# A change to a kernel

A Trainium2 kernel in raw Bass. Each change is traced through the code before it is run; then its result is given, and at the end why.

## The inputs

From the reference program:

~~~python
D_MODEL = 1024
BATCH = 1
SEQ = 512
DEPTH = 1
N_MEM = 256
D_MIX = D_MODEL
D_HYENA = D_MIX // 2
HYENA_GROUPS = 8
HYENA_ORDER = 2
D_MLSTM = D_MIX - D_HYENA
MLSTM_HEADS = 4
MLSTM_HEAD_DIM = D_MLSTM // MLSTM_HEADS
MLSTM_CHUNK = 64
FILTER_BANDS = 16
FILTER_EMB = 1 + 2 * FILTER_BANDS
FILTER_HIDDEN = 64
FILTER_DIRS = 2
FILTER_CH = HYENA_ORDER * FILTER_DIRS * D_HYENA
FILTER_OUT_SCALE = 0.05
DECAY_TARGET = 1e-2
SHORT_DECAY_PCT = 0.3
LONG_DECAY_PCT = 1.5
XATTN_HEADS = 4
XATTN_HEAD_DIM = D_MODEL // XATTN_HEADS
D_FF = 4 * D_MODEL
EPS = 1e-6
HY_COLS = (HYENA_ORDER + 1) * D_HYENA
ML_QK_COLS = 2 * D_MLSTM
ML_GATE_COLS = 4 * MLSTM_HEADS
D_IN_PROJ = HY_COLS + ML_QK_COLS + 2 * D_MLSTM + ML_GATE_COLS
CHUNK = 64
CONV_WIDTH = D_MODEL
CONV_GROUPS = 16
CONV_K = 3
LRU_WIDTH = D_MODEL
LRU_HEADS = 16
LRU_HEAD_DIM = LRU_WIDTH // LRU_HEADS
LRU_CONV_K = 4
LRU_C = 8.0
D_FF_2 = ((-(-8 * D_MODEL // 3)) + 255) // 256 * 256
RMS_EPS = 1e-6
def setup_inputs(seed=0):
    out = dict(first_inputs(seed))
    for name, value in second_inputs(seed + 1).items():
        if name != "x":
            out[name + "_2"] = value
    return out
def setup_inputs(seed=0):
    import zlib
    import numpy as np
    out = dict(_drawn_inputs(seed))
    spreads = {}
    factors = {'hy_filt_freq1': 8.0,
     'hy_filt_freq2': 8.0,
     'hy_norm_g': 4.124,
     'ml_conv_b': 4.245,
     'ml_norm_g': 3.862,
     'norm_x_g': 8.0,
     'norm_mem_g': 8.0,
     'norm_ff_g': 2.793,
     'lru_ba_2': 24.096,
     'lru_bx_2': 8.0,
     'gate_bias_2': 8.0,
     'ln2_g_2': 4.804}
    for name, (base, spread) in spreads.items():
        noise = np.random.default_rng([zlib.crc32(name.encode()), seed]).standard_normal(out[name].shape)
        drawn = base * np.exp(spread * noise) if base else spread * noise
        out[name] = jnp.asarray(drawn.astype(out[name].dtype))
    for name, factor in factors.items():
        out[name] = (out[name] * factor).astype(out[name].dtype)
    return out
~~~

## The kernel

This version passes the check below. Parts that the changes do not touch are left out, as marked.

~~~python
import math
from contextlib import ExitStack
import numpy as np
import concourse.bass as bass
from concourse import mybir
F32 = mybir.dt.float32
F32R = mybir.dt.float32r
ALU = mybir.AluOpType
ACT = mybir.ActivationFunctionType
AX = mybir.AxisListType
# ... lines 11 to 23 stand in the diff
S_VO = S_SPEC + N_SPEC
S_QK = S_VO + N_VO
S_GATE = S_QK + N_QK
S_Z = S_GATE + N_GATE
S_HY = S_Z + N_Z
S_WOUT = S_HY + 2 * N_HY
# ... lines 30 to 36 left out
N_STRIPS = S_FFN + N_FFN
E_SPEC = N_KV
E_VO = E_SPEC + N_SPEC
E_QK = E_VO + N_VO
E_GATE = E_QK + N_QK
E_Z = E_GATE + N_GATE
E_HY = E_Z + N_Z
E_WOUT = E_HY + 8
E_WQ = E_WOUT + N_SQ
E_XO = E_WQ + N_SQ
E_FF = E_XO + N_SQ
E_IN = E_FF + N_FF
# ... lines 49 to 55 stand in the diff
BLOCKS_FIRST = 3 * KT
FFN_CHUNKS = (8, 8, 6)
COLUMNS = (("mix_g", 8), ("tc0", 12), ("tc1", 12), ("tc2", 12), ("tcb", 12), ("qc0", 8), ("qc1", 8), ("qc2", 8),
           ("qcb", 8), ("gate_b", 4), ("x_g", 8), ("mem_g", 8), ("ff_g", 8), ("fin_g", 8), ("ln1_g", 8),
           ("ca0", 8), ("ca1", 8), ("ca2", 8), ("cb0", 8), ("cb1", 8), ("cb2", 8), ("cb3", 8), ("cbb", 8),
           ("ba", 8), ("bx", 8), ("lam", 8), ("gba", 8), ("gbb", 8), ("ln2_g", 8), ("fin2_g", 8),
           ("hy_g", 4), ("ml_g", 4), ("fb1", 1), ("fr1", 1), ("fb2", 1), ("fr2", 1), ("not0", 4))
# ... lines 63 to 69 left out
KB = 1024
# ... lines 71 to 75 left out
class Chain:
    def __init__(self, eng, sem):
        self.eng, self.sem, self.n, self.off = eng, sem, 0, 0
    def add(self, ins):
        ins.then_inc(self.sem, 1)
        self.n += 1
    def sync(self):
        self.eng.wait_ge(self.sem, self.off + self.n)
# ... lines 84 to 101 left out
def build(nc, A, out):
    ctx = ExitStack()
    with ctx:
        def at(name, cols, offset, dt=F32):
            return nc.alloc_sbuf_tensor_at("m_" + name, [P, cols], dt, offset=SBUF0 + offset)
        def sem(name):
            return ctx.enter_context(nc.semaphore(name))
        raw = at("raw", RING * STRIP, 0)
        w_lo = at("w_lo", RING * STRIP, 0, F32R)
        w_hi = at("w_hi", RING * STRIP, 16 * KB, F32R)
        h = at("h", KT * T, 96 * KB)
        XH = at("XH", KT * T, 64 * KB, F32R)
        XL = at("XL", KT * T, 80 * KB, F32R)
# ... lines 115 to 131 left out
        cbuf = at("cbuf", 2 * T, 188 * KB + 128)
        czA = at("czA", T, 46 * KB)
        pbuf = at("pbuf", T + 2, 192 * KB + 5632)
        W = at("W", 2 * 10 * P, 32 * KB)
        gM = at("gM", 2 * T, 42 * KB)
        gF = at("gF", 2 * T, 32 * KB)
        gA = at("gA", 2 * T, 36 * KB)
        gE = at("gE", 2 * T, 108 * KB)
        gX = at("gX", 2 * T, 112 * KB)
        gY = at("gY", 2 * T, 116 * KB)
        sel = at("sel", 4 * P, 192 * KB + 3584)
        ZH = at("ZH", TT * T, 136 * KB + 128, F32R)
        ZL = at("ZL", TT * T, 144 * KB + 128, F32R)
        QH = at("QH", 4 * T, 120 * KB, F32R)
        QL = at("QL", 4 * T, 128 * KB, F32R)
        skip = at("skip", 2 * T, 192 * KB + 3584)
        ftmp = at("ftmp", 2 * T, 188 * KB + 128)
        memf = at("memf", KT * MEM, 152 * KB)
        mem_sq = at("mem_sq", KT * MEM, 64 * KB)
        NH = at("NH", KT * MEM, 160 * KB, F32R)
        NL = at("NL", KT * MEM, 168 * KB, F32R)
        K = at("K", KT * MEM, 48 * KB)
        V = at("V", 2 * D, 56 * KB)
        Q = at("Q", KT * T, 136 * KB)
        PR = at("PR", 2 * TT * MEM, 112 * KB)
        PT = at("PT", 2 * T, 120 * KB)
# ... lines 158 to 177 left out
        s0 = at("s0", T, small + 9760)
        s1 = at("s1", T, small + 11808)
        acc = at("acc", T, small + 13856)
        misc = at("misc", 80, small + 15904)
        def col(name, k=0, rows=P):
            return const[0:rows, COL[name] + k:COL[name] + k + 1]
        def dcol(name, k):
            return const[:, bass.ds(k + COL[name], 1)]
        ps = ctx.enter_context(nc.psum_tensor("ps", [P, 8, T], F32))
        def tile(buf, k):
            return buf[:, k * T:(k + 1) * T]
# ... lines 189 to 193 left out
        def f(ap):
            return ap.bitcast(F32)
        landed = [sem(f"landed{i}") for i in range(RING)]
        hi_ready = sem("hi_ready")
        lo_ready = sem("lo_ready")
        pe_done = sem("pe_done")
# ... lines 200 to 228 left out
        z_conv = sem("z_conv")
# ... lines 230 to 243 left out
        m_out = sem("m_out")
        m_outused = sem("m_outused")
        n_inv = sem("n_inv")
        n_root = sem("n_root")
        y_ready = sem("y_ready")
# ... lines 249 to 254 stand in the diff
        mem_sqr = sem("mem_sqr")
        mem_col = sem("mem_col")
        s_done = sem("s_done")
        s_max = sem("s_max")
        s_exp = sem("s_exp")
# ... lines 260 to 282 left out
        def causal(n):
            d, j = n // TT % 2, n % TT
            return slice(0, (j + 1) * P) if d else slice(j * P, T)
        def weights(n, tt=None):
            d, j, r = n // TT % 2, n % TT, causal(n)
            at0 = P * (10 + j * (j + 1) // 2) if d else P * (TT * j - j * (j - 1) // 2)
            if tt is None:
                return W[:, at0:at0 + r.stop - r.start]
# ... lines 291 to 293 left out
        def _(sp):
# ... lines 295 to 298 left out
            full, rest = divmod(N_STRIPS - RING, RING)
            with sp.Fori(0, full) as i:
                for u in range(RING):
                    sp.wait_ge(pe_done, i * RING + u + 1)
# ... lines 303 to 305 left out
            for u in range(rest):
                n = RING + full * RING + u
                sp.wait_ge(pe_done, n - RING + 1)
# ... lines 309 to 314 left out
        def _(pool):
            def low(slot):
                c = slice(slot * STRIP, (slot + 1) * STRIP)
                nc.gpsimd.tensor_tensor(w_lo[:, c], raw[:, c], f(w_hi[:, c]), ALU.subtract).then_inc(lo_ready, 1)
            full, rest = divmod(N_STRIPS, RING)
            with pool.Fori(0, full) as i:
                for u in range(RING):
                    pool.wait_ge(hi_ready, i * RING + u + 1)
                    low(u)
            for u in range(rest):
                pool.wait_ge(hi_ready, full * RING + u + 1)
                low(u)
        @block.tensor
        def _(pe):
            def three(dst, slot, k, xh, xl, first, last):
                c = slice(slot * STRIP + k * P, slot * STRIP + (k + 1) * P)
                pe.matmul(dst, w_hi[:, c], xh, start=first, stop=False)
                pe.matmul(dst, w_hi[:, c], xl, start=False, stop=False)
                return pe.matmul(dst, w_lo[:, c], xh, start=False, stop=last)
            def strip(n, slot, bank, xh, xl, kt=KT, taken=None, needs=None, counts=None, width=T):
# ... lines 335 to 339 left out
                for k in range(kt):
                    if counts is not None:
                        pe.wait_ge(counts[0], counts[1] + (k + 1))
                    mm = three(ps[:, bank, 0:width], slot, k, xh[:, k * width:(k + 1) * width],
                               xl[:, k * width:(k + 1) * width], k == 0, k == kt - 1)
                mm.then_inc(pe_done, 1)
# ... lines 346 to 355 left out
            for n in range(N_KV):
# ... lines 357 to 359 left out
                elif n % 2:
# ... lines 361 to 365 left out
                    for mt in range(2):
                        for k in range(KT):
# ... lines 368 to 371 left out
                            mm = pe.matmul(dst, NL[:, a], both[0][:, :, k, :], start=False, stop=(k == KT - 1))
                    mm.then_inc(pe_done, 2)
                if n == 0:
                    pe.wait_ge(mem_sqr, 1)
                    for k in range(KT):
                        mm = pe.matmul(ps[:, 7, 0:MEM], ones, mem_sq[:, k * MEM:(k + 1) * MEM],
                                       start=(k == 0), stop=(k == KT - 1))
                    mm.then_inc(norm_all, 1)
# ... lines 380 to 382 left out
                if n == 3:
                    pe.wait_ge(norm_rstd, 1)
                    for mt in range(2):
                        mm = pe.matmul(ps[:, 6, mt:mt + 1], rstd[0:1, mt * P:(mt + 1) * P], ones[0:1, 0:1],
                                       start=True, stop=True)
                    mm.then_inc(mem_col, 1)
                if n in TAPS_AFTER:
# ... lines 390 to 396 left out
                    for g in range(4):
                        mm = pe.matmul(ps[:, 4 + g, :], hid[0:64, tt * P:(tt + 1) * P],
                                       w3[0:64, g * T:(g + 1) * T], start=True, stop=True)
                    mm.then_inc(f_tap, 1)
            pe.wait_ge(evac, E_SPEC)
            pe.wait_ge(f_pair, 2 * TT)
            for s in range(N_SPEC):
# ... lines 404 to 407 left out
                for part in range(2 if s < 4 else 1):
                    for o in range(2):
                        for k in range(TT):
                            mm = three(ps[:, (s % 2) * 4 + part * 2 + o, :], n % RING, part * TT + k,
                                       tap(part, 0, o * TT + k), tap(part, 1, o * TT + k), k == 0, k == TT - 1)
                mm.then_inc(pe_done, 1)
# ... lines 414 to 416 left out
            def transposed(bank, b):
                for tt in range(TT):
                    mm = pe.transpose(ps[:, bank, tt * P:(tt + 1) * P], cbuf[:, b * T + tt * P:b * T + (tt + 1) * P],
# ... lines 420 to 433 left out
            def z_turn(m):
                pe.wait_ge(z_conv, m + 1)
                if m:
                    pe.wait_ge(z_kept, m)
                else:
                    pe.wait_ge(vo_kept, N_VO)
                transposed(4, 0).then_inc(z_turned, 1)
            def blocks(first, end):
                for b in range(first, end):
# ... lines 443 to 449 left out
                    mm = three(ps[:, 2 + m % 2, :], n % RING, k, tile(XH, k), tile(XL, k), k == 0, k == KT - 1)
                    if k == KT - 1:
                        mm.then_inc(pe_done, 1)
            blocks(0, BLOCKS_FIRST)
            pe.wait_ge(g_rows, 1)
            for q, src in enumerate((gA, gE)):
                if q:
                    pe.wait_ge(g_em, 1)
                for d in range(2):
                    for tt in range(TT):
                        c = q * 32 + (d * TT + tt) * 4
                        mm = pe.transpose(ps[:, 7, c:c + 4], src[0:4, d * T + tt * P:d * T + (tt + 1) * P],
                                          ident[0:4, 0:4])
            mm.then_inc(g_cols, 1)
            pe.wait_ge(qk_free, N_QK + 2)
# ... lines 465 to 471 left out
            def outputs(unit):
# ... lines 473 to 478 left out
                for tt in range(TT):
                    js = range(tt, TT) if d else range(tt + 1)
                    for j in js:
                        v = (hd * TT + j) * (P + 1)
                        mm = pe.matmul(ps[:, 6 + tt // 2, (tt % 2) * 256:(tt % 2) * 256 + P + 1],
                                       weights(unit * TT + j, tt), VX[:, v:v + P + 1],
                                       start=(j == js[0]), stop=(j == js[-1]))
                mm.then_inc(m_out, 1)
# ... lines 487 to 499 left out
            z_turn(N_Z - 1)
            outputs(7)
            def back(first, tiles, count0):
                for q in range(4):
                    b = 6 + q % 2
                    if q >= 2:
                        pe.wait_ge(mixed, count0 + q - 1)
                    for tt in range(TT):
                        c = (first + q) * T + tt * P
# ... lines 509 to 543 stand in the diff
            pe.wait_ge(ld_h, 16)
            square(S_WOUT, E_WOUT, XH, XL, N_SQ)
            norm(2)
            square(S_WQ, E_WQ, YH, YL, N_SQ, (x_ready, KT))
            def scores(hd):
                if hd >= 2:
                    pe.wait_ge(s_exp, TT * (hd - 1))
                for tt in range(TT):
                    for dt in range(2):
                        c = 2 * hd + dt
                        mm = pe.matmul(ps[:, (hd % 2) * 6 + tt // 2, (tt % 2) * MEM:(tt % 2 + 1) * MEM],
                                       Q[:, c * T + tt * P:c * T + (tt + 1) * P], K[:, c * MEM:(c + 1) * MEM],
                                       start=(dt == 0), stop=(dt == 1))
                    mm.then_inc(s_done, 1)
            pe.wait_ge(evac, E_XO)
            scores(0)
            for hd in range(4):
# ... lines 561 to 565 left out
                for mt in range(2):
                    for tt in range(TT):
                        c = (hd % 2) * TT * MEM + tt * MEM + mt * P
                        mm = pe.transpose(ps[:, 2 + mt, tt * P:(tt + 1) * P], PR[:, c:c + P], ident)
                mm.then_inc(s_t, 1)
# ... lines 571 to 573 left out
                for dt in range(2):
                    for mt in range(2):
                        c = mt * D + (2 * hd + dt) * P
                        mm = pe.matmul(ps[:, 4 + dt, :], V[:, c:c + P], PT[:, mt * T:(mt + 1) * T],
                                       start=(mt == 0), stop=(mt == 1))
                    mm.then_inc(s_o, 1)
# ... lines 580 to 592 left out
            with pe.Fori(0, 4) as i:
                for v in range(2):
                    for u in range(6):
# ... lines 596 to 604 left out
                        for g in range(2):
                            mm = three(ps[:, 4 + g, :], s, g, uH[:], uL[:], True, True)
                        mm.then_inc(pe_done, 1)
# ... lines 608 to 627 left out
        def _(act):
# ... lines 629 to 639 left out
            def root(n, dst=rstd):
                act.wait_ge(norm_inv, n + 1)
                c = slice(0, MEM if n == 0 else T)
                act.activation(dst[:, c], s0[:, c], ACT.Sqrt).then_inc(norm_rstd, 1)
# ... lines 644 to 666 left out
            for q in range(2 * TT):
                tt, o = divmod(q, 2)
                act.wait_ge(f_sd, q + 1)
                for kind in range(2):
                    ins = act.activation(tap(kind, 0, o * TT + tt), tile(sd[q % 2], kind), ACT.Copy)
                    if kind:
                        ins.then_inc(f_hi, 1)
                    else:
                        ins.then_inc(achain, 1)
# ... lines 676 to 681 left out
            for s in range(N_SPEC):
                ahead(S_SPEC + s)
                act.wait_ge(pe_done, S_SPEC + s + 1)
                for part in range(2 if s < 4 else 1):
                    for o in range(2):
                        dst = HB[:, o * T:(o + 1) * T] if s == 4 else tile((Hc, Hs)[part], o * TT + s)
                        ins = act.activation(dst, ps[:, (s % 2) * 4 + part * 2 + o, :], ACT.Copy)
                        if o == 1 and (part == 1 or s == 4):
                            ins.then_inc(evac, 1)
                        else:
                            ins.then_inc(achain, 1)
# ... lines 693 to 711 left out
            act.wait_ge(qk_free, N_QK + 2)
# ... lines 713 to 738 left out
            act.wait_ge(z_conv, N_Z)
            act.wait_ge(m_row, 8)
            act.dma_start(skip[:], A["skip"]).then_inc(ld_skip, 16)
# ... lines 742 to 744 left out
            act.activation(misc[:, 0:16], misc[:, 16:32], ACT.Sqrt).then_inc(n_root, 1)
# ... lines 746 to 748 left out
            act.activation(misc[:, 0:32], misc[:, 32:64], ACT.Sqrt).then_inc(n_root, 1)
            act.wait_ge(mixed, 8)
# ... lines 751 to 755 left out
            def exps(hd):
# ... lines 757 to 760 left out
                for tt in range(TT):
                    c = b * TT * MEM + tt * MEM
                    act.activation(PR[:, c:c + MEM], ps[:, b * 6 + tt // 2, (tt % 2) * MEM:(tt % 2 + 1) * MEM],
                                   ACT.Exp, bias=misc[:, b * 16 + 4 + tt:b * 16 + 5 + tt], scale=1.0 / 16,
                                   accum_out=misc[:, b * 16 + 8 + tt:b * 16 + 9 + tt]).then_inc(s_exp, 1)
# ... lines 766 to 774 left out
            act.activation(misc[:, 8:16], misc[:, 0:8], ACT.Exp, scale=-1.0).then_inc(sp_exp, 1)
# ... lines 776 to 778 left out
            with act.Fori(0, 4) as i:
                for v in range(2):
                    for u in range(6):
# ... lines 782 to 790 left out
                        if u == 4:
                            act.wait_ge(lru_q, i * 2 + (v + 1))
                            act.activation(t2[10][:], s0[:], ACT.Sqrt).then_inc(lru_r, 1)
# ... lines 794 to 796 left out
            with act.Fori(0, KT) as m:
                for u in range(4):
                    ahead_in(m, 4, S_MG + u)
                    if u % 2 == 0:
                        act.wait_ge(mg_in, m * 2 + (u // 2 + 1))
                        act.activation((s0, s1)[u // 2][:], (s0, s1)[u // 2][:], ACT.Sigmoid).then_inc(mg_sig, 1)
# ... lines 803 to 822 left out
        def _(dve):
            ch = Chain(dve, dchain)
            def split(dh, dl, src, scale, done, n_done=1):
                ch.add(dve.tensor_scalar(dh, src, scale, None, ALU.mult))
                ch.sync()
                dve.scalar_tensor_tensor(dl, src, scale, f(dh), ALU.mult, ALU.subtract).then_inc(done, 1)
            def norm_start(n):
# ... lines 830 to 832 left out
                dve.reciprocal(s0[:], s1[:]).then_inc(norm_inv, 1)
# ... lines 834 to 862 left out
            def sums_and_differences(tt):
                dve.wait_ge(f_tap, tt + 1)
                for o in range(2):
# ... lines 866 to 880 left out
                    dve.tensor_tensor(tile(sd[q % 2], 1), s0[:], s1[:], ALU.subtract).then_inc(f_sd, 1)
# ... lines 882 to 884 left out
            def low_taps(q):
# ... lines 886 to 889 left out
                dve.tensor_tensor(tap(1, 1, k), tile(sd[q % 2], 1), f(tap(1, 0, k)), ALU.subtract).then_inc(f_pair, 1)
# ... lines 891 to 902 left out
            dve.reciprocal(s0[:, 0:MEM], s1[:, 0:MEM]).then_inc(norm_inv, 1)
            dve.wait_ge(norm_rstd, 1)
            for n in range(N_KV):
                dve.wait_ge(pe_done, n + 1)
# ... lines 907 to 914 left out
                if n == 3:
                    dve.wait_ge(mem_col, 1)
                    dve.tensor_copy(misc[:, 0:2], ps[:, 6, 0:2]).then_inc(f_mem, 1)
# ... lines 918 to 933 left out
            dve.wait_ge(pe_done, S_VO)
            ch.add(dve.memset(pbuf[:], 0.0))
            ch.add(dve.memset(VX[:].rearrange("p (a c) -> p a c", c=P + 1)[:, :, P:P + 1], 1.0))
            ch.sync()
            for u in range(N_VO):
                dve.wait_ge(pe_done, S_VO + u + 1)
                if u >= 2:
                    dve.wait_ge(t_done, u - 1)
                dve.tensor_tensor(cbuf[:, (u % 2) * T:(u % 2 + 1) * T], ps[:, u % 4, :], rstd[:], ALU.mult
                                  ).then_inc(evac, 1)
            dve.wait_ge(t_done, N_VO)
            with ch.loop(N_QK // 4, 8) as i:
                for u in range(4):
                    m = i * 4 + u
                    dve.wait_ge(pe_done, i * 4 + (S_QK + u + 1))
                    dve.tensor_tensor(pbuf[:, 1:T + 1], ps[:, u, :], rstd[:], ALU.mult).then_inc(evac, 1)
                    dve.wait_ge(evac, i * 4 + (E_QK + u + 1))
                    ch.add(dve.tensor_scalar(s0[:], pbuf[:, 1:T + 1], dcol("qc1", m), dcol("qcb", m),
                                             ALU.mult, ALU.add))
                    ch.sync()
                    ch.add(dve.scalar_tensor_tensor(s1[:], pbuf[:, 0:T], dcol("qc0", m), s0[:], ALU.mult, ALU.add))
                    ch.sync()
                    dve.wait_ge(qk_free, i * 4 + (u + 1))
                    dve.scalar_tensor_tensor(cbuf[:, (u % 2) * T:(u % 2 + 1) * T], pbuf[:, 2:T + 2],
                                             dcol("qc2", m), s1[:], ALU.mult, ALU.add).then_inc(conv, 1)
                    dve.wait_ge(conv, i * 4 + (u + 1))
            dve.wait_ge(qk_free, N_QK + 2)
            def z_convolved(m):
                dve.wait_ge(pe_done, S_Z + m + 1)
                if m:
                    dve.wait_ge(z_conv, m)
                dve.tensor_tensor(pbuf[:, 1:T + 1], ps[:, 2 + m % 2, :], rstd[:], ALU.mult).then_inc(evac, 1)
                dve.wait_ge(evac, E_Z + m + 1)
                ch.add(dve.tensor_scalar(czA[:], pbuf[:, 1:T + 1], col("tc1", m), col("tcb", m), ALU.mult, ALU.add))
                ch.sync()
                ch.add(dve.scalar_tensor_tensor(cbuf[:, T:2 * T], pbuf[:, 0:T], col("tc0", m), czA[:],
                                                ALU.mult, ALU.add))
# ... lines 971 to 978 stand in the diff
                q = slice(32 * d, 32 * d + 4)
                ch.add(dve.tensor_tensor(gF[g, d * T:(d + 1) * T], ps[q, 0, :], rstd[q, :], ALU.mult))
                q = slice(64 + 32 * d, 68 + 32 * d)
                ins = dve.tensor_tensor(gA[g, d * T:(d + 1) * T], ps[q, 0, :], rstd[q, :], ALU.mult)
                if d:
                    ins.then_inc(evac, 1)
                else:
                    ch.add(ins)
# ... lines 987 to 989 left out
            for d in range(2):
                for buf, k in ((gF, d), (gA, 2 + d)):
                    x = buf[g, d * T:(d + 1) * T]
                    ch.add(dve.tensor_scalar(x, x, col("gate_b", k, 4), None, ALU.add))
# ... lines 994 to 997 left out
            ch.add(dve.scalar_tensor_tensor(gY[g, :], gF[g, :], 0.0, gX[g, :], ALU.min, ALU.subtract))
# ... lines 999 to 1005 left out
            ch.add(dve.tensor_tensor(gA[g, :], gA[g, :], gF[g, :], ALU.subtract))
# ... lines 1007 to 1016 left out
            dve.tensor_copy(misc[:, 0:64], ps[:, 7, 0:64]).then_inc(g_colsv, 1)
# ... lines 1018 to 1036 left out
            def outputs(unit):
# ... lines 1038 to 1040 left out
                den, inv = misc[:, 64:68], misc[:, 72:76]
# ... lines 1042 to 1051 left out
                for tt in range(TT):
                    c = slice(tt * P, (tt + 1) * P)
                    r = misc[:, 72 + tt:73 + tt]
                    if d == 0:
                        ins = dve.tensor_scalar(acc[:, c], num[:, tt, 0:P], r, None, ALU.mult)
                    else:
                        ins = dve.scalar_tensor_tensor(acc[:, c], num[:, tt, 0:P], r, acc[:, c], ALU.mult, ALU.add)
                    if tt < TT - 1:
                        ch.add(ins)
                ins.then_inc(m_outused, 1)
# ... lines 1062 to 1071 left out
                ch.add(dve.tensor_reduce(sums[:, hd * TT:(hd + 1) * TT], acc[:].rearrange("p (a c) -> p a c", a=TT),
                                         AX.X, ALU.add))
            arg(0)
            for n in range(STEPS):
# ... lines 1076 to 1081 left out
                    outputs(n // TT - 1)
                for m in range(3, N_Z):
                    if min(first_step((m + 1) * KT) + 1, STEPS - 1) == n:
                        z_convolved(m)
            def tview(first, tt):
# ... lines 1087 to 1100 stand in the diff
            ch.sync()
            dve.reciprocal(misc[:, 16:32], misc[:, 16:32]).then_inc(n_inv, 1)
            dve.wait_ge(n_root, 1)
            for hd in range(4):
                o = tile(TM, 12 + hd).rearrange("p (a c) -> p a c", a=TT)
                r = misc[:, hd * TT:(hd + 1) * TT].rearrange("p (a c) -> p a c", c=1).to_broadcast([P, TT, P])
                ins = dve.tensor_tensor(o, o, r, ALU.mult)
                if hd < 3:
                    ch.add(ins)
            ins.then_inc(y_ready, 1)
# ... lines 1111 to 1124 stand in the diff
                    ch.add(dve.tensor_tensor(s1[:], zs, hs, ALU.mult))
                    ch.add(dve.tensor_tensor(ta, zc, hs, ALU.mult))
                    dve.tensor_tensor(tb, zs, tile(HB, o) if j == 0 else hc, ALU.mult).then_inc(evac, 1)
                    ch.sync()
                    dve.wait_ge(evac, E_HY + o * TT + j + 1)
                    ch.add(dve.tensor_tensor(s0[:], s0[:], s1[:], ALU.subtract))
                    ch.add(dve.tensor_tensor(ta, ta, tb, ALU.add))
                    ch.sync()
                    b = (j % 2) * 2
                    ch.add(dve.tensor_copy(tile(QH, b), s0[:]))
                    ch.add(dve.tensor_copy(tile(QH, b + 1), ta))
                    ch.sync()
                    ch.add(dve.tensor_tensor(tile(QL, b), s0[:], f(tile(QH, b)), ALU.subtract))
# ... lines 1138 to 1158 stand in the diff
            dve.reciprocal(misc[:, 32:64], misc[:, 0:32]).then_inc(n_inv, 1)
            dve.wait_ge(n_root, 2)
            for tt in range(TT):
                r = misc[:, tt * 8:(tt + 1) * 8].rearrange("p (j g c) -> p j g c", j=4, c=1).to_broadcast([P, 4, 2, 64])
                zg = tview(0, tt).rearrange("p j (g c) -> p j g c", g=2)
                ins = dve.tensor_tensor(zg, zg, r, ALU.mult)
                if tt < TT - 1:
                    ch.add(ins)
# ... lines 1167 to 1173 stand in the diff
                with ch.loop(2, 12) as i:
                    for u in range(4):
                        hm = h[:, bass.ds(i * (4 * T) + u * T, T)]
                        dve.wait_ge(pe_done, i * 4 + (first_s + u + 1))
                        dve.tensor_tensor(hm, hm, ps[:, u, :], ALU.add).then_inc(evac, 1)
                        dve.wait_ge(evac, i * 4 + (first_e + u + 1))
                        ch.sync()
                        split(dh[:, bass.ds(i * (4 * T) + u * T, T)], dl[:, bass.ds(i * (4 * T) + u * T, T)], hm,
# ... lines 1182 to 1188 left out
            with dve.Fori(0, 2) as i:
                for u in range(4):
                    dve.wait_ge(pe_done, i * 4 + (S_WQ + u + 1))
                    dve.tensor_tensor(Q[:, bass.ds(i * (4 * T) + u * T, T)], ps[:, u, :], rstd[:], ALU.mult
                                      ).then_inc(evac, 1)
            def maxima(hd):
# ... lines 1195 to 1197 left out
                for b in range(2):
                    ch.add(dve.tensor_reduce(misc[:, m + 2 * b:m + 2 * b + 2],
                                             ps[:, (hd % 2) * 6 + b, :].rearrange("p (a c) -> p a c", a=2),
                                             AX.X, ALU.max))
                ch.sync()
                dve.tensor_scalar(misc[:, m + 4:m + 8], misc[:, m:m + 4], -1.0 / 16, None, ALU.mult
                                  ).then_inc(s_max, 1)
            def outputs_pair(hd):
                for dt in range(2):
                    k = 2 * hd + dt
                    dve.wait_ge(s_o, k + 1)
                    split(tile(XH, k), tile(XL, k), ps[:, 4 + dt, :], 1.0, o_pair)
            maxima(0)
            for hd in range(4):
# ... lines 1212 to 1217 left out
                for tt in range(TT):
                    c = hd % 2 * TT * MEM + tt * MEM
                    x = PR[:, c:c + MEM]
                    ins = dve.tensor_scalar(x, x, misc[:, m + 12 + tt:m + 13 + tt], None, ALU.mult)
                    if tt < TT - 1:
                        ch.add(ins)
                ins.then_inc(s_prob, 1)
# ... lines 1225 to 1260 left out
            def hidden_chunk(c):
                with ch.loop(2, 8) as i:
                    for u in range(4):
                        dve.wait_ge(pe_done, c * 16 + i * 4 + (S_FF + u + 1))
# ... lines 1265 to 1272 left out
            with ch.loop(3, 16) as c:
                hidden_chunk(c)
                with dve.Fori(0, 2) as i:
                    for u in range(4):
                        hm = h[:, bass.ds(i * (4 * T) + u * T, T)]
                        dve.wait_ge(pe_done, c * 16 + i * 4 + (S_FF + 8 + u + 1))
# ... lines 1279 to 1282 left out
            with ch.loop(2, 6 * 4) as i:
                for u in range(4):
# ... lines 1285 to 1287 left out
                    dve.wait_ge(pe_done, i * 4 + (S_FF + n + 1))
# ... lines 1289 to 1307 left out
            dve.reciprocal(s0[:], s1[:]).then_inc(norm_inv, 1)
# ... lines 1309 to 1313 left out
            with ch.loop(4, 2 * 18) as i:
                for v in range(2):
                    mt = i * 2 + v
                    to = bass.ds(i * (2 * T) + v * T, T)
                    def result(w):
                        dve.wait_ge(pe_done, i * 12 + (S_IN + v * 6 + w + 1))
# ... lines 1320 to 1335 left out
                    dve.wait_ge(pe_done, i * 12 + (S_IN + v * 6 + 3))
# ... lines 1337 to 1356 left out
                    dve.tensor_tensor(AL[:, to], t2[2][:], f(AH[:, to]), ALU.subtract).then_inc(a_ready, 1)
# ... lines 1358 to 1360 left out
                    dve.scalar_tensor_tensor(s0[:], s0[:], 1.0, t2[9][:], ALU.add, ALU.mult).then_inc(lru_q, 1)
# ... lines 1362 to 1376 left out
            with ch.loop(KT, 3) as mt:
                for u in range(4):
                    buf = (s0, s1)[u // 2]
                    dve.wait_ge(pe_done, mt * 4 + (S_MG + u + 1))
# ... lines 1381 to 1400 left out
            for size in FFN_CHUNKS:
                with ch.loop(size // 2, 4) as i:
                    for u in range(4):
                        dve.wait_ge(pe_done, i * 4 + (s + u + 1))
                        if u % 2 == 0:
                            dve.tensor_tensor(t2[u // 2][:], ps[:, u, :], rstd[:], ALU.mult).then_inc(evac, 1)
                            continue
                        dve.tensor_tensor(s0[:], ps[:, u, :], rstd[:], ALU.mult).then_inc(evac, 1)
                        dve.wait_ge(evac, i * 4 + (e + u + 1))
                        dve.wait_ge(act_out, i * 2 + (done + u // 2 + 1))
                        ch.add(dve.tensor_tensor(s1[:], s0[:], t2[u // 2][:], ALU.mult))
                        ch.sync()
                        to = bass.ds(i * (2 * T) + (u // 2) * T, T)
                        split(FH[:, to], FL[:, to], s1[:], 1.0, hidden)
                        dve.wait_ge(hidden, i * 2 + (32 + done + u // 2 + 1))
                s, e, done = s + 2 * size, e + 2 * size, done + size
                with dve.Fori(0, 2) as i:
                    for u in range(4):
                        hm = h[:, bass.ds(i * (4 * T) + u * T, T)]
                        dve.wait_ge(pe_done, i * 4 + (s + u + 1))
# ... lines 1421 to 1428 left out
            ch.sync()
            dve.sem_inc(norm_sum, 1)
            norm(6, 7)
            for k in range(KT):
                dve.scalar_tensor_tensor(tile(h, k), tile(h, k), col("fin2_g", k), rstd[:], ALU.mult, ALU.mult
# ... lines 1434 to 1458 stand in the diff
    w = np.float32(2 * math.pi / T) * np.arange(T, dtype=np.float32)[:, None]
    bands = np.linspace(1e-4, 15, 16, dtype=np.float32)[None, :]
    arg = (bands * w).astype(np.float32).astype(np.float64)
    feat = np.concatenate([t, np.cos(arg), -np.sin(arg)], axis=1).astype(np.float32)
    ends = [math.log(1e-2) / x for x in (1.5, 0.3)]
    deltas = np.linspace(ends[0], ends[1], T, dtype=np.float32)
    decay = np.exp(-(t * np.abs(deltas)[None, :]).astype(np.float64)).astype(np.float32)
    return spec, order, feat, decay
def kernel(**inputs):
    import concourse.bacc as _bacc
    from concourse.bass_utils import run_bass_kernel_spmd as _run
    x = {k: np.asarray(v) for k, v in inputs.items()}
    x = {k: (v[0] if v.ndim > 1 else v) for k, v in x.items()}
    spec, order, feat, decay = _tables()
    def strips(w, kt=8):
        k, n = w.shape
        s = w.reshape(k // P, P, n // P, P).transpose(2, 1, 0, 3).reshape(n // P, P, k)
        if k < STRIP:
            s = np.concatenate([s, np.zeros((n // P, P, STRIP - k), w.dtype)], axis=2)
        return s
    w_in = x["w_in"]
    gates = np.zeros((D, P), np.float32)
    for at, g in ((0, 1), (32, 3), (64, 0), (96, 2)):
        gates[:, at:at + 4] = w_in[:, 3584 + 4 * g:3584 + 4 * g + 4]
    parts = [strips(x["xa_wk"]), strips(x["xa_wv"]), spec,
             strips(w_in[:, 2560:3584]), strips(w_in[:, 1536:2560]), strips(gates), strips(w_in[:, 0:1536]),
             order, order, strips(x["w_out"]), strips(x["xa_wq"]), strips(x["xa_wo"])]
# ... lines 1486 to 1488 left out
    for m in range(KT):
        lru = np.zeros((P, STRIP), np.float32)
        for g, w in enumerate((x["lru_wa_2"], x["lru_wx_2"])):
# ... lines 1492 to 1495 left out
    parts.append(np.stack([ga, woa, gb, wob], axis=1).reshape(-1, P, STRIP))
    parts.append(strips(x["w_o_2"]))
    gate, up = strips(x["w_ffn_gate_2"]), strips(x["w_ffn_up_2"])
    both = np.stack([gate, up], axis=1)
    at = 0
# ... lines 1501 to 1557 left out
~~~

## The check

Each version is built for the chip and then run in the instruction-level simulator with its race detector on. The run must end, and the outputs must be finite and agree with the reference within bounds. A version can fail by a data race, a semaphore race, a deadlock, NaN or inf, wrong values, a read of memory that it has not written, or a refusal by the build. The simulator fills memory that was never written with NaN and refuses most reads of bytes that still belong to an earlier tile.

## Change 1, to the kernel above

~~~diff
--- before.py
+++ after.py
@@ -11,13 +11,14 @@
 P = 128
 T = 512
 TT = T // P
+HALF = T // 2
 D = 1024
 KT = D // P
 MEM = 256
 EPS = 1e-6
 RING = 4
 STRIP = 8 * P
-N_SPEC, N_VO, N_QK, N_GATE, N_Z, N_HY = 5, 8, 8, 1, 12, 8
+N_SPEC, N_VO, N_QK, N_GATE, N_Z, N_HY = 5, 8, 8, 1, 12, 4
 N_KV, N_SQ, N_FF, N_IN, N_MG, N_FFN = 16, 8, 64, 48, 32, 68
 S_KV = 0
 S_SPEC = S_KV + N_KV
@@ -49,7 +50,7 @@
 E_MG = E_IN + N_IN
 E_WO2 = E_MG + N_MG
 E_FFN = E_WO2 + N_SQ
-HY_ORDER = [("F", 0), ("F", 1), ("I", 0), ("F", 2), ("I", 1), ("F", 3), ("I", 2), ("I", 3)]
+HY_ORDER = (("F", 0), ("F", 1), ("F", 2), ("I", 0), ("F", 3), ("I", 1), ("I", 2), ("I", 3))
 TAPS_AFTER = (3, 6, 9, 13)
 STEPS = 4 * 2 * TT
 BLOCKS = N_Z * KT
@@ -249,6 +250,7 @@
         y_back = sem("y_back")
         mixed = sem("mixed")
         z_ready = sem("z_ready")
+        freq = sem("freq")
         p_ready = sem("p_ready")
         i_used = sem("i_used")
         mem_ready = sem("mem_ready")
@@ -509,35 +511,39 @@
                         mm = pe.transpose(ps[:, b, tt * P:(tt + 1) * P], TM[:, c:c + P], ident)
                     mm.then_inc(y_back, 1)
             for o in range(2):
-                pe.wait_ge(z_ready, TT * (o + 1))
+                pe.wait_ge(z_ready, 2 * (o + 1))
                 if o == 0:
                     pe.wait_ge(m_w, STEPS)
                     pe.wait_ge(evac, E_HY)
                 for q, (kind, j) in enumerate(HY_ORDER):
-                    n = S_HY + o * N_HY + q
+                    n = S_HY + o * N_HY + (2 if kind == "I" else 0) + j // 2
                     pe.wait_ge(lo_ready, n + 1)
                     if o == 0 and q == 2:
                         pe.wait_ge(y_ready, 1)
                         back(12, 4, 0)
+                    b = (j % 2) * 2
                     if kind == "F":
                         if o or j >= 2:
                             pe.wait_ge(evac, E_HY + o * TT + j - 1)
                         for part in range(2):
-                            for k in range(TT):
-                                mm = three(ps[:, (j % 2) * 2 + part, :], n % RING, part * TT + k,
-                                           tile(ZH, k), tile(ZL, k), k == 0, k == TT - 1)
+                            half = (part + j // 2) % 2
+                            for k in range(2):
+                                mm = three(ps[:, b + part, :], n % RING, b * 2 + part * 2 + k,
+                                           tile(ZH, half * 2 + k), tile(ZL, half * 2 + k), k == 0, k == 1)
+                        mm.then_inc(pe_done if j % 2 else freq, 1)
                     else:
                         pe.wait_ge(p_ready, o * TT + j + 1)
                         if j == 0:
                             pe.wait_ge(mixed, 4)
                             if o:
                                 pe.wait_ge(i_used, TT)
-                        for tt in range(TT):
-                            for part in range(2):
-                                b = (j % 2) * 2 + part
-                                mm = three(ps[:, 4 + tt, :], n % RING, part * TT + tt, tile(QH, b), tile(QL, b),
-                                           j == 0 and part == 0, j == 3 and part == 1)
-                    mm.then_inc(pe_done, 1)
+                        for part in range(2):
+                            half = (part + j // 2) % 2
+                            for k in range(2):
+                                mm = three(ps[:, 4 + half * 2 + k, :], n % RING, b * 2 + part * 2 + k,
+                                           tile(QH, b + part), tile(QL, b + part), j == 0, j == 3)
+                        if j % 2:
+                            mm.then_inc(pe_done, 1)
             pe.wait_ge(y_ready, 2)
             back(0, 4, 4)
             pe.wait_ge(mixed, 8)
@@ -971,8 +977,10 @@
                 ch.sync()
                 if m:
                     dve.wait_ge(z_turned, m)
-                dve.scalar_tensor_tensor(cbuf[:, 0:T], pbuf[:, 2:T + 2], col("tc2", m), cbuf[:, T:2 * T],
-                                         ALU.mult, ALU.add).then_inc(z_conv, 1)
+                ch.add(dve.scalar_tensor_tensor(cbuf[:, 0:HALF], pbuf[:, 2:HALF + 2], col("tc2", m),
+                                                cbuf[:, T:T + HALF], ALU.mult, ALU.add))
+                dve.scalar_tensor_tensor(cbuf[:, HALF:T], pbuf[:, T + 1:HALF + 1:-1], col("tc2", m),
+                                         cbuf[:, 2 * T - 1:T + HALF - 1:-1], ALU.mult, ALU.add).then_inc(z_conv, 1)
             g = slice(0, 4)
             dve.wait_ge(pe_done, S_GATE + 1)
             for d in range(2):
@@ -1087,14 +1095,21 @@
                 return TM[:, first * T:(first + 4) * T].rearrange("p (j t c) -> p j t c", j=4, t=TT)[:, :, tt, :]
             def v3(ap):
                 return ap.rearrange("p (j c) -> p j c", c=P)
-            def z_pair(tt):
-                ch.add(dve.tensor_copy(v3(tile(ZH, tt)), tview(0, tt)))
-                ch.sync()
-                dve.tensor_tensor(v3(tile(ZL, tt)), tview(0, tt), v3(f(tile(ZH, tt))), ALU.subtract
-                                  ).then_inc(z_ready, 1)
+            def z_pairs():
+                for k in range(2):
+                    for half, (x, op) in enumerate(((s0, ALU.add), (s1, ALU.subtract))):
+                        ch.add(dve.tensor_tensor(v3(x[:]), tview(0, k), tview(0, 2 + k), op))
+                    ch.sync()
+                    for half, x in enumerate((s0, s1)):
+                        ch.add(dve.tensor_copy(tile(ZH, half * 2 + k), x[:]))
+                    ch.sync()
+                    ch.add(dve.tensor_tensor(tile(ZL, k), s0[:], f(tile(ZH, k)), ALU.subtract))
+                    dve.tensor_tensor(tile(ZL, 2 + k), s1[:], f(tile(ZH, 2 + k)), ALU.subtract).then_inc(z_ready, 1)
+                    z_pairs.n += 1
+                    dve.wait_ge(z_ready, z_pairs.n)
+            z_pairs.n = 0
             dve.wait_ge(z_kept, 4)
-            for tt in range(TT):
-                z_pair(tt)
+            z_pairs()
             outputs(7)
             ch.sync()
             ch.add(dve.tensor_scalar(misc[:, 16:32], sums[:], 1.0 / P, EPS, ALU.mult, ALU.add))
@@ -1111,14 +1126,19 @@
             for q in range(4):
                 dve.wait_ge(y_back, q + 1)
                 split(tile(XH, 4 + q), tile(XL, 4 + q), ps[:, 6 + q % 2, :], col("ml_g", q), mixed)
+            def skip_product(o):
+                for tt in range(TT):
+                    ch.add(dve.tensor_tensor(tview(0, tt), tview(0, tt), v3(skip[:, o * T:(o + 1) * T]), ALU.mult))
             dve.wait_ge(z_kept, N_Z)
             ta, tb = ftmp[:, 0:T], ftmp[:, T:2 * T]
             dve.wait_ge(ld_skip, 16)
             for o in range(2):
-                for q, (kind, j) in enumerate(HY_ORDER):
-                    if kind == "I":
-                        continue
-                    dve.wait_ge(pe_done, S_HY + o * N_HY + q + 1)
+                skip_product(o)
+                for j in range(TT):
+                    if j % 2:
+                        dve.wait_ge(pe_done, S_HY + o * N_HY + j // 2 + 1)
+                    else:
+                        dve.wait_ge(freq, o * 2 + j // 2 + 1)
                     zc, zs = ps[:, (j % 2) * 2, :], ps[:, (j % 2) * 2 + 1, :]
                     hc, hs = tile(Hc, o * TT + j), tile(Hs, o * TT + j)
                     ch.add(dve.tensor_tensor(s0[:], zc, hc, ALU.mult))
@@ -1138,21 +1158,26 @@
                     dve.tensor_tensor(tile(QL, b + 1), ta, f(tile(QH, b + 1)), ALU.subtract).then_inc(p_ready, 1)
                     dve.wait_ge(p_ready, o * TT + j + 1)
                 dve.wait_ge(pe_done, S_HY + (o + 1) * N_HY)
-                for tt in range(TT):
-                    ch.sync()
-                    ch.add(dve.tensor_tensor(v3(s0[:]), tview(0, tt), v3(skip[:, o * T:(o + 1) * T]), ALU.mult))
-                    ch.sync()
-                    dve.tensor_tensor(s1[:], s0[:], ps[:, 4 + tt, :], ALU.add).then_inc(i_used, 1)
-                    dve.wait_ge(i_used, o * TT + tt + 1)
-                    ch.add(dve.tensor_tensor(tview(0, tt), v3(s1[:]), tview(4 + 4 * o, tt), ALU.mult))
-                    ch.sync()
-                    if o == 0:
-                        z_pair(tt)
-                    else:
-                        ch.add(dve.tensor_tensor(v3(s0[:]), tview(0, tt), tview(0, tt), ALU.mult))
+                for k in range(2):
+                    for half, (x, op) in enumerate(((s0, ALU.add), (s1, ALU.subtract))):
+                        dve.tensor_tensor(x[:], ps[:, 4 + k, :], ps[:, 6 + k, :], op).then_inc(i_used, 1)
+                    dve.wait_ge(i_used, o * TT + 2 * k + 2)
+                    for tt, x in ((k, s0), (2 + k, s1)):
+                        ch.add(dve.tensor_tensor(v3(x[:]), v3(x[:]), tview(0, tt), ALU.add))
+                    ch.sync()
+                    for tt, x in ((k, s0), (2 + k, s1)):
+                        ch.add(dve.tensor_tensor(tview(0, tt), v3(x[:]), tview(4 + 4 * o, tt), ALU.mult))
+                    ch.sync()
+                    if o:
+                        for tt, x in ((k, s0), (2 + k, s1)):
+                            ch.add(dve.tensor_tensor(v3(x[:]), tview(0, tt), tview(0, tt), ALU.mult))
                         ch.sync()
-                        ch.add(dve.tensor_reduce(misc[:, tt * 8:(tt + 1) * 8],
-                                                 s0[:].rearrange("p (a c) -> p a c", a=8), AX.X, ALU.add))
+                        for tt, x in ((k, s0), (2 + k, s1)):
+                            ch.add(dve.tensor_reduce(misc[:, tt * 8:(tt + 1) * 8],
+                                                     x[:].rearrange("p (a c) -> p a c", a=8), AX.X, ALU.add))
+                        ch.sync()
+                if o == 0:
+                    z_pairs()
             ch.sync()
             ch.add(dve.tensor_scalar(misc[:, 0:32], misc[:, 0:32], 1.0 / 64, EPS, ALU.mult, ALU.add))
             ch.sync()
@@ -1167,7 +1192,18 @@
             ins.then_inc(y_ready, 1)
             for q in range(4):
                 dve.wait_ge(y_back, 4 + q + 1)
-                split(tile(XH, q), tile(XL, q), ps[:, 6 + q % 2, :], col("hy_g", q), mixed)
+                b = 6 + q % 2
+                halves = ((0, ps[:, b, 0:HALF]), (HALF, ps[:, b, T - 1:HALF - 1:-1]))
+                for at0, src in halves:
+                    ch.add(dve.tensor_scalar(XH[:, q * T + at0:q * T + at0 + HALF], src, col("hy_g", q), None, ALU.mult))
+                ch.sync()
+                for at0, src in halves:
+                    c = slice(q * T + at0, q * T + at0 + HALF)
+                    ins = dve.scalar_tensor_tensor(XL[:, c], src, col("hy_g", q), f(XH[:, c]), ALU.mult, ALU.subtract)
+                    if at0:
+                        ins.then_inc(mixed, 1)
+                    else:
+                        ch.add(ins)
             def residual(first_s, first_e, gain, dh, dl):
                 ch.sync()
                 ch.add(dve.memset(acc[:], 0.0))
@@ -1434,25 +1470,25 @@
                                          ).then_inc(y_final, 1)
 def _tables():
     n = np.arange(T)[:, None]
-    k = np.arange(T)[None, :]
+    k = np.concatenate([np.arange(0, T, 2), np.arange(1, T, 2)])[None, :]
     ang = 2 * np.pi * ((n * k) % (2 * T)) / (2 * T)
     cos, sin = np.cos(ang), np.sin(ang)
-    alt = np.where(np.arange(T) % 2 == 0, 1.0, -1.0)
-    cos_nyq, sin_nyq = cos.copy(), sin.copy()
-    cos_nyq[:, 0] = alt
-    sin_nyq[:, 0] = alt
-    weight = np.full((T, 1), 2.0 / (2 * T))
-    weight[0] = 1.0 / (2 * T)
-    inv_c, inv_s = cos * weight, sin * 2.0 / (2 * T)
-    inv_s[0] = alt / (2 * T)
+    cos_nyq = cos.copy()
+    cos_nyq[:, 0] = np.where(np.arange(T) % 2 == 0, 1.0, -1.0)
+    m = 2 * np.arange(HALF)[:, None] + 1
+    ang = 2 * np.pi * ((m * k) % (4 * T)) / (4 * T)
+    z_cos, z_sin = np.cos(ang), np.sin(ang)
+    z_sin[:, 0] = np.where(np.arange(HALF) % 2 == 0, 1.0, -1.0)
+    weight = np.full((T, 1), 1.0 / T)
+    weight[0] = 0.5 / T
+    inverse = (z_cos.T * weight, z_sin.T * weight)
     def blk(mat, r, c):
         return mat[r * P:(r + 1) * P, c * P:(c + 1) * P]
     zero = np.zeros((P, P))
     spec = [[blk(cos, k_, s) for k_ in range(TT)] + [blk(sin, k_, s) for k_ in range(TT)] for s in range(TT)]
     spec.append([blk(cos_nyq, k_, 0) for k_ in range(TT)] + [zero] * TT)
-    fwd = [[blk(cos, k_, j) for k_ in range(TT)] + [blk(sin_nyq, k_, j) for k_ in range(TT)] for j in range(TT)]
-    inv = [[blk(inv_c, j, t) for t in range(TT)] + [blk(inv_s, j, t) for t in range(TT)] for j in range(TT)]
-    order = [{"F": fwd, "I": inv}[kind][j] for kind, j in HY_ORDER]
+    order = [[blk(part, t_, j) for j in pair for part in (z_cos, z_sin) for t_ in range(2)] for pair in ((0, 1), (2, 3))]
+    order += [[blk(part, j, t_) for j in pair for part in inverse for t_ in range(2)] for pair in ((0, 1), (2, 3))]
     pack = lambda strips: np.stack([np.concatenate(s, axis=1) for s in strips]).astype(np.float32)
     spec, order = pack(spec), pack(order)
     t = np.linspace(0.0, 1.0, T, dtype=np.float32)[:, None]
~~~

### Trace

1. Hunks in order.
   - Constants: adds `HALF` = 256, `N_HY` goes 8 to 4, and `HY_ORDER` becomes F0 F1 F2 I0 F3 I1 I2 I3.
   - Semaphores: adds `freq`.
   - PE Hyena loop: strip index, banks 0-7, `ZH/ZL`, `QH/QL`, `pe_done`, `freq`.
   - `z_convolved`: the second half of `cbuf` is written reversed.
   - `z_pairs`: `s0`, `s1`, `ZH/ZL`, `z_ready`.
   - DVE Hyena loop: `skip_product`, waits on `pe_done` or `freq`.
   - DVE result: banks 4-7, `i_used`, `TM`, `misc`.
   - Last splits: reversed reads of banks 6 and 7 into `XH/XL`.
   - `_tables`: folded cosine and sine matrices with permuted frequencies.

2. Strip counts. `n = S_HY + o * N_HY + (2 if kind == "I" else 0) + j // 2` gives, for o=0, F0,F1: +0; F2,F3: +1; I0,I1: +2; I2,I3: +3. `pe_done` increments after F1, F3, I1 and I3, which is strip order. I0 uses strip +2 before strip +1 is retired. The ring has four slots, so both stay resident. `_tables` makes 2+2 strips per order of 8 blocks each, which fills `STRIP`. Block index `b * 2 + part * 2 + k` runs 0..3 for even j and 4..7 for odd j, which matches `for j in pair for part ... for t_ in range(2)`. `E_WOUT = E_HY + 8` still equals 2*TT `evac` increments. The ACT hi-conversion lines around 742-748 are left out.

3. Reversal. `pbuf[:, T + 1:HALF + 1:-1]` covers indices 513..258, 256 elements. `cbuf[:, 2 * T - 1:T + HALF - 1:-1]` covers 1023..768, also 256. Position 256+i therefore holds t = 511-i. The final splits undo it by reading `T - 1:HALF - 1:-1`, 511..256. The negative step is a legal element step within the partition. The skip term multiplies elements kept in the same stored order, so the order of time does not matter to it.

4. Mathematics. With θ = π f (t+1/2)/T, the mirrored sample has cos (-1)^f cos θ and sin -(-1)^f sin θ. Even f: cosine takes the sum, sine the difference. Odd f: the opposite. `half = (part + j // 2) % 2` gives exactly this, as j 0,1 hold even and j 2,3 odd frequencies. Nyquist is in sine column 0, where `(-1)^t` is antisymmetric about the centre and half 1 is the difference. `HB` supplies its filter value. Weights are 1/T and 0.5/T. On the inverse each bank 4..7 gets one `three` per j, with start at j=0 and stop at j=3. Closed.

5. `z_ready`. Each `z_pairs()` call makes 2 increments, 4 in all. PE waits `2 * (o + 1)`, so 2 and then 4. Before PE passes, all four ZH and ZL tiles are written: the last increment is on the later DVE instruction of an in-order queue. `s0` is rewritten at k=1 only after the wait on `z_ready`. Closes.

6. PSUM banks 0-3. F2 reuses banks 0,1 and waits `evac >= E_HY + 1`, i.e. j=0's reads. F3 reuses 2,3 and waits +2. For o=1 F0 waits +3 and F1 waits +4. DVE j=0 waits `freq >= 1`, j=2 `freq >= 2`; j=1 and j=3 wait `pe_done` +1 and +2. The products see finished spectra.

7. Buffer reuse of `QH/QL`: DVE uses `b = (j % 2) * 2`, so j=0 and j=2 both write tiles 0 and 1. What keeps j=2 from overwriting while I0 reads? The old order was F0 F1 I0 F2 I1 F3. DVE for j=2 waited `pe_done` of F2 at q=3, count +4, which came after I0. For j=3 the wait was on F3 at q=5, after I1.

8. The new order, o=0. PE issues F2, whose last matmul does `mm.then_inc(pe_done if j % 2 else freq, 1)`, so `freq` = 2. PE then passes `p_ready >= 1` and issues I0, reading `tile(QH, 0)`, `tile(QL, 0)`, `tile(QH, 1)` and `tile(QL, 1)` in 12 matmuls. DVE at j=2 waits only `freq >= 2`. Its following waits are `evac >= E_HY + 3`, its own product, and `dchain`, again its own. It then issues `ch.add(dve.tensor_copy(tile(QH, b), s0[:]))` with b = 0. The printed body from the product lines to `p_ready` is contiguous and has no wait on anything I0 increments. I0 itself increments nothing, since `if j % 2` excludes it. The write to QH tile 0 and I0's read of it are unordered.

9. Does another semaphore order them indirectly? `mixed` and `i_used` are waited on by PE only, and `z_ready` is earlier. `p_ready` goes from DVE to PE. None helps. The matmuls complete in program order, but `freq` comes from before I0, so it says nothing of I0.

10. Same question for j=3: DVE waits `pe_done >= S_HY + 2`, produced by F3. PE issues I1 after F3, and I1 reads tiles 2 and 3 as j=1 wrote them. DVE j=3 overwrites tiles 2 and 3 with no wait on I1, which increments `pe_done` to +3 only at its end. This is a second unordered pair, and it repeats for o=1. If DVE is faster, the data is also wrong.

11. DVE result lines. `dve.tensor_tensor(x[:], ps[:, 4 + k, :], ps[:, 6 + k, :], op)` takes two tensor inputs from PSUM. The Trainium skill's PSUM page says a VectorE instruction may take at most one: given two, the chip reads the second as zeros and reports no error. The half-1 sum would be dropped and both halves would equal A. This is a fault too: wrong values on the chip, or a refusal if the builder tests for it. The skill does not say that the builder tests for it, and its "report no error" describes a chip run that was reached.

12. `i_used`: two increments per k, 4 per o. The wait `o * TT + 2 * k + 2` gives 2, 4, 6, 8. PE for o=1 waits 4 before restarting banks 4-7. `skip_product(o)` alters `tview(0, tt)` after `z_pairs()` has read it. For o=0 `outputs(7)` and several syncs intervene; for o=1 it follows the z_ready wait on the same in-order queue. The last `XH/XL` splits increment `mixed` once per q. Closed.

13. Ranking: the `QH/QL` overwrite has no ordering path on any schedule, and execution meets it at o=0, j=2, before the two-PSUM read is reached. The two-PSUM operand would come first only if the builder refuses it. The forecast is a data race on `QH/QL` between the vector write for j=2 and the matmul reads of I0, with a build refusal as the main alternative.

Verdict before the run: it fails with a data race (chance of passing: 4 in 100).

### Result

The version was refused by the build.

~~~text
AssertionError: tensor_tensor: in0 and in1 cannot both be in PSUM; an instruction reads at most one non-scalar input from PSUM (copy one to SBUF first)
  line 1590, in kernel: build(nc, aps, out)
  line 828, in build: @block.vector
  line 1163, in _: dve.tensor_tensor(x[:], ps[:, 4 + k, :], ps[:, 6 + k, :], op).then_inc(i_used, 1)
~~~

## Trying a fix

Step 11 found this fault: the refused `tensor_tensor` at line 1163 takes `ps[:, 4 + k, :]` as in0 and `ps[:, 6 + k, :]` as in1. One needs an SBUF copy; `ta` is free after the last `p_ready` wait. Steps 8 and 10's race is mended too.

~~~diff
--- before.py
+++ after.py
@@ -543,6 +543,5 @@
                                 mm = three(ps[:, 4 + half * 2 + k, :], n % RING, b * 2 + part * 2 + k,
                                            tile(QH, b + part), tile(QL, b + part), j == 0, j == 3)
-                        if j % 2:
-                            mm.then_inc(pe_done, 1)
+                        mm.then_inc(pe_done if j % 2 else freq, 1)
             pe.wait_ge(y_ready, 2)
             back(0, 4, 4)
@@ -1139,5 +1138,5 @@
                         dve.wait_ge(pe_done, S_HY + o * N_HY + j // 2 + 1)
                     else:
-                        dve.wait_ge(freq, o * 2 + j // 2 + 1)
+                        dve.wait_ge(freq, o * 4 + j // 2 + 1)
                     zc, zs = ps[:, (j % 2) * 2, :], ps[:, (j % 2) * 2 + 1, :]
                     hc, hs = tile(Hc, o * TT + j), tile(Hs, o * TT + j)
@@ -1152,4 +1151,8 @@
                     ch.sync()
                     b = (j % 2) * 2
+                    if j == 2:
+                        dve.wait_ge(freq, o * 4 + 3)
+                    elif j == 3:
+                        dve.wait_ge(pe_done, S_HY + o * N_HY + 3)
                     ch.add(dve.tensor_copy(tile(QH, b), s0[:]))
                     ch.add(dve.tensor_copy(tile(QH, b + 1), ta))
@@ -1160,6 +1163,8 @@
                 dve.wait_ge(pe_done, S_HY + (o + 1) * N_HY)
                 for k in range(2):
+                    ch.add(dve.tensor_copy(ta, ps[:, 6 + k, :]))
+                    ch.sync()
                     for half, (x, op) in enumerate(((s0, ALU.add), (s1, ALU.subtract))):
-                        dve.tensor_tensor(x[:], ps[:, 4 + k, :], ps[:, 6 + k, :], op).then_inc(i_used, 1)
+                        dve.tensor_tensor(x[:], ps[:, 4 + k, :], ta, op).then_inc(i_used, 1)
                     dve.wait_ge(i_used, o * TT + 2 * k + 2)
                     for tt, x in ((k, s0), (2 + k, s1)):
~~~

Each combination now reads one PSUM tensor and `ta`, and `i_used` still counts four per order. `freq` counts F0, F2, I0 and I2, so its wait for 3 holds j=2 until I0 has read `QH/QL`; `pe_done` at +3 holds j=3 until I1 has. Neither I0 nor I1 needs a later product, so no cycle is seen. The main risk is the first use of `s0` and `s1` in `z_pairs`, whose earlier users are partly left out. Chance of passing: 77 in 100.

The patched version passed the check.

The run confirms that the build accepts the new operands and that the whole patched version passes the check; it was not run on a chip. The patch cures the fault, at the price of one more copy and sync per k. The `freq` and `pe_done` waits on I0 and I1 were not tested alone. Issuing I0 before F2 would cover j=2 only; j=3 would still need its wait.

## Why change 1 failed

The deciding rule is that a VectorE instruction may take at most one tensor input from PSUM. The Trainium skill's PSUM page states it, and the builder tests it. The earlier kernel's `dve.tensor_tensor(s1[:], s0[:], ps[:, 4 + tt, :], ALU.add)` kept it, because its other input was the SBUF buffer `s0`.

Behind the refusal stood the `QH/QL` reuse. A buffer may be overwritten only when the reads of its old contents are ordered before the write, and the old `HY_ORDER` gave that by placing I0 before F2 and I1 before F3, whose `pe_done` counts the vector engine waited for.

On a chip. The build refuses this version, so no program exists and nothing reaches a chip.

The trace in hindsight. Step 13 went wrong. Step 11 had quoted the exact line and the one-PSUM-input rule, then left it open whether the builder tests for it. Step 13 ranked the `QH/QL` overwrite first because "execution meets it" at o=0, j=2. That compares positions inside a run, whereas the check says "Each version is built for the chip and then run". Both operands are plain slices of `ps`, visible when the instruction is built, and the check's list names "a refusal by the build".

Step 9 is also false where it says that `mixed` and `i_used` are waited on by PE only: `dve.wait_ge(i_used, o * TT + 2 * k + 2)` is a wait on the vector engine, and `act.wait_ge(mixed, 8)` is one on the scalar engine. Its conclusion stands, because the vector engine raises both semaphores in the printed code and I0 raises neither.

The race of steps 7 to 10 follows from the printed code, but no run showed it: the refused version never ran, and the patched version already holds the waits on I0 and I1.

To carry over. When a change gives a VectorE instruction two tensor inputs, check that at most one of them is in PSUM. Where an operand breaks a stated hardware rule and is visible at build time, ask first whether the build refuses it, because a refusal comes before any race that needs a run.
